# A change to a kernel

A Trainium2 kernel in raw Bass. Each change is traced through the code before it is run; then its result is given, and at the end why.

## The inputs

From the reference program:

~~~python
D_MODEL = 1024
BATCH = 1
SEQ = 1024
DEPTH = 1
PLE_DIM = 256
W_CONV = D_MODEL
CONV_GROUPS = 8
CONV_K = 31
HG_HEAD_DIM = 128
W_HGRN = D_MODEL
HG_HEADS = W_HGRN // HG_HEAD_DIM
W_MIX = W_CONV + W_HGRN
CHUNK = 64
EPS = 1e-6
W_IN_COLS = 3 * W_CONV + 4 * W_HGRN
_first_inputs = first_inputs
_narrow_inputs = first_inputs
Q_BLOCK = 128
MAX_STREAM_OFFSET = 4096
D_RNN = D_MODEL
LRU_BLOCK_W = 256
LRU_BLOCKS = D_RNN // LRU_BLOCK_W
CONV_W = 4
LRU_C = 8.0
MLA_HEADS = 16
V_HEAD = D_MODEL // MLA_HEADS
QK_NOPE = 64
QK_ROPE = 32
QK_HEAD = QK_NOPE + QK_ROPE
Q_LORA = 768
KV_LORA = 256
ROPE_THETA = 10000.0
N_BRANCH = 2
IN_SPLITS = (D_RNN, D_RNN, Q_LORA, KV_LORA, QK_ROPE, N_BRANCH * D_MODEL)
D_IN = sum(IN_SPLITS)
N_GROUPS = 4
EXPERTS_PER_GROUP = 8
N_EXPERTS = N_GROUPS * EXPERTS_PER_GROUP
TOP_K = 2
D_EXPERT = 256
MOE_BLOCK = 128
_drawn_inputs = setup_inputs
def setup_inputs(seed=0):
    out = dict(first_inputs(seed))
    for name, value in second_inputs(seed + 1).items():
        if name != "x":
            out[name + "_2"] = value
    return out
def setup_inputs(seed=0):
    import zlib
    import numpy as np
    out = dict(_drawn_inputs(seed))
    spreads = {}
    factors = {'norm_mix_g_2': 8.0,
     'w_in_2': 2.791,
     'conv_w_2': 22.648,
     'conv_b_2': 64.0,
     'lru_wa_2': 64.0,
     'lru_ba_2': 64.0,
     'lru_wx_2': 64.0,
     'lru_bx_2': 64.0,
     'lru_lambda_2': 64.0,
     'q_a_g_2': 8.0,
     'w_uq_2': 8.0,
     'kv_a_g_2': 8.0,
     'w_ukv_2': 8.0,
     'q_norm_g_2': 8.0,
     'k_norm_g_2': 8.0,
     'w_out_2': 2.752,
     'norm_ffn_g_2': 8.0,
     'router_group_w_2': 6.4,
     'router_group_b_2': 64.0,
     'router_expert_w_2': 6.262,
     'router_expert_b_2': 55.729,
     'w_gate_2': 5.892,
     'w_up_2': 5.533,
     'w_down_2': 5.532}
    for name, (base, spread) in spreads.items():
        noise = np.random.default_rng([zlib.crc32(name.encode()), seed]).standard_normal(out[name].shape)
        drawn = base * np.exp(spread * noise) if base else spread * noise
        out[name] = __import__('jax').numpy.asarray(drawn.astype(out[name].dtype))
    for name, factor in factors.items():
        out[name] = (out[name] * factor).astype(out[name].dtype)
    return out
~~~

## The kernel

This version passes the check below. Parts that the changes do not touch are left out, as marked.

~~~python
from contextlib import ExitStack
import numpy as np
import concourse.bass as bass
from concourse import mybir
from concourse.bass import ds
ALU = mybir.AluOpType
ACT = mybir.ActivationFunctionType
AX = mybir.AxisListType
F32 = mybir.dt.float32
F32R = mybir.dt.float32r
I32 = mybir.dt.int32
U8 = mybir.dt.uint8
# ... lines 13 to 15 left out
NT = T // P
# ... lines 17 to 30 left out
    before = np.triu(np.ones((P, P), np.float32), 1)
# ... lines 32 to 49 left out
def build(nc, a, out):
    ctx = ExitStack()
    with ctx:
# ... lines 53 to 75 left out
        ident, mean, before = square[:, 0, :], square[:, 1, :], square[:, 2, :]
# ... lines 77 to 79 left out
        arena = region("arena", [P, ARENA])
# ... lines 81 to 1026 left out
        NG, GH = 4, 4
        NTILES, NHEADS, NPAIRS = NG * NT, NG * GH, NG * GH // 2
        SCALE = 96 ** -0.5
        VTOK = part(0, (NT, NHEADS, 64))
# ... lines 1031 to 1136 left out
        s_pv = sem("s_pv")
        s_y = sem("s_y")
# ... lines 1139 to 1162 left out
        with nc.Block() as block:
            @block.sync
            def _(sp):
# ... lines 1166 to 1290 left out
                for h in range(NHEADS):
                    if h + 1 < NHEADS:
# ... lines 1293 to 1297 left out
                    if h + 4 < NHEADS:
# ... lines 1299 to 1304 left out
            def _(pe):
# ... lines 1306 to 1480 left out
                        for i, (x, y) in enumerate(passes((LATHI, LATLO), w)):
                            last = pe.matmul(o, x[:, k, m * P:(m + 1) * P], y, start=(k in (0, 6) and i == 0),
                                             stop=(k in (5, 7) and i == 2))
                    last.then_inc(s_qkv, 1)
                def turn_head(h, u):
                    if u == 0:
                        pe.wait_ge(s_qkin[h % 2], 32 * (h // 2) + 32)
                    if h == 0:
                        pe.wait_ge(s_latlo, NT)
                    elif u == 0:
                        pe.wait_ge(s_top, NT * (h - 1) + NT - 1)
                    else:
                        pe.wait_ge(s_toplo, h)
                    for m in range(NT):
                        last = pe.transpose(level(u)[0:96, m * P:(m + 1) * P], QKIN[h % 2][u][:, m, :], ident)
                    last.then_inc(s_turn7, 1)
                def trial(h, i):
                    if i < 2:
                        pe.wait_ge(s_fhi, 2 * h + 2)
                        pe.wait_ge(s_flo, 2 * h + i + 1)
                    else:
                        pe.wait_ge(s_top, NT * h + i - 1)
                    for c0 in range(0, (i + 1) * P, HALF):
                        c1 = min(c0 + HALF, (i + 1) * P)
                        last = pe.matmul(level(i)[:, c0:c1], QFHI[h % 3][0:96, i * P:(i + 1) * P],
                                         KFHI[h % 3][0:96, c0:c1], start=True, stop=True)
                    last.then_inc(s_trial, 1)
                def turn_tops(h):
                    pe.wait_ge(s_top, NT * (h + 1))
                    pe.transpose(PS[0:NT, 6, 0:P], TOPS[h % 2], ident).then_inc(s_topturn, 1)
                def scores(h, k):
                    if k == 0:
                        pe.wait_ge(s_flo, 2 * h + 2)
                        pe.wait_ge(s_toprow, 32 * h + 32)
                        pe.wait_ge(s_edge, min(h, 2) + 1)
                    if h or k >= 2:
                        pe.wait_ge(s_prob, NUNIT * h + k - 1)
                    else:
                        pe.wait_ge(s_qev, NTILES)
                    q0, q1 = queries(k)
                    j, f = UNITS[k][1], h % 3
                    for i, (x, y) in enumerate(passes((KFHI[f], KFLO[f]), (QFHI[f], QFLO[f]))):
                        last = pe.matmul(PS[:, 2 + k % 2, 0:q1 - q0], x[0:97, j * P:(j + 1) * P], y[0:97, q0:q1],
                                         start=(i == 0), stop=(i == 2))
                    last.then_inc(s_score, 1)
                def values(h, k):
                    half, j = UNITS[k]
                    if k == 0:
                        pe.wait_ge(s_vx, h // 2 + 1)
                        pe.wait_ge(s_zero7, 1)
                    if j == 0 and (h or half):
                        pe.wait_ge(s_y, max(2 * h - 1 + half, 0))
                    pe.wait_ge(s_prob, NUNIT * h + k + 1)
                    q0, q1 = queries(k)
                    pe.matmul(PS[:, half, q0 - half * HALF:HALF], VX[h // 2 % 2][:, j, h % 2 * 64:h % 2 * 64 + P],
                              prob_of(h, k)[0][:, 0:q1 - q0], start=(j == 0), stop=(j == 4 * half + 3)
                              ).then_inc(s_pv, 1)
                for m in range(3):
                    turn_latents(m)
                for n in range(NTILES):
                    g, m = divmod(n, NT)
                    project_heads(g, m)
                    if n < 2:
                        for k in ((3, 4), (5, 6, 7))[n]:
                            turn_latents(k)
                    if g == NG - 1:
                        if m == 0:
                            turn_head(0, 0)
                            turn_head(0, 1)
                        if 2 <= m < 6:
                            trial(0, 2 * m - 4)
                            trial(0, 2 * m - 3)
                        if m == 6:
                            turn_tops(0)
                turn_head(1, 0)
                turn_head(1, 1)
                for h in range(NHEADS):
                    scores(h, 0)
                    scores(h, 1)
                    for k in range(NUNIT):
# ... lines 1561 to 1572 stand in the diff
                def weight_hi(b, n):
                    act.wait_ge(s_rland[n % 2], 8 * NX * b + 16 * (n // 2) + 16)
                    w = weight_of(b, n)
                    split_hi(act, w[1][n % 2][:], w[0][n % 2]).then_inc(s_rwhi, 1)
                def evacuate(b, n, more=True):
                    evacuate_one(b, n)
                    if more or n < NX - 2:
                        weight_hi(b + (n + 2) // NX, (n + 2) % NX)
                def evacuate_one(b, n):
                    act.wait_ge(s_rproj, NX * b + n + 1)
                    t, pair, later = n % 2, banks(2 * (n % 2)), not (isinstance(b, int) and b == 0)
                    if n < 2:
                        if later:
                            act.wait_ge(s_xa, 2 * b)
                        act.activation(RPAD[t][:, 3:], pair, ACT.Copy).then_inc(s_revac, 1)
                    elif n >= 6:
                        if later:
                            act.wait_ge(s_sigst[t], 16 * b)
                        act.activation(SIGB[t], pair, ACT.Sigmoid).then_inc(s_revac, 1)
                    else:
                        if later:
                            act.wait_ge(s_mt, 2 * b + t - 1)
                        act.activation((GELU if n < 4 else SIG)[t], pair,
                                       ACT.Gelu_apprx_tanh if n < 4 else ACT.Sigmoid).then_inc(s_revac, 1)
                def lru_gates(b, t):
                    act.wait_ge(s_ri, 2 * b + t + 1)
                    if not (isinstance(b, int) and b == 0):
                        act.wait_ge(s_mt, 2 * b + t - 1)
                    act.activation(REC[t], banks(4), ACT.Sigmoid, bias=col("lru_ba", 2 * b + t))
                    act.activation(INP[t], banks(6), ACT.Sigmoid, bias=col("lru_bx", 2 * b + t)).then_inc(s_riev, 1)
                def block_of(b, more=True):
                    for n in range(3):
                        evacuate(b, n)
                    lru_gates(b, 0)
                    evacuate(b, 3)
                    lru_gates(b, 1)
                    act.wait_ge(s_la, 2 * b + 2)
                    for t in range(2):
                        act.activation(AEXP[t], REC[t], ACT.Exp)
                    for t in range(2):
                        act.activation(THMUL[t], REC[t], ACT.Tanh, scale=-1.0)
                    act.drain()
                    for t in range(2):
                        act.activation(REC[t], THMUL[t], ACT.Ln, bias=one)
                    act.drain()
                    for t in range(2):
                        act.activation(REC[t], REC[t], ACT.Exp, scale=-0.5)
                    for t in range(2):
                        act.activation(THMUL[t], THMUL[t], ACT.Sqrt, scale=2.0).then_inc(s_mroot, 1)
                    for n in range(4, NX):
                        if n == NX - 1 and not more:
                            for k in range(2):
                                stream_hi(act, k, W6RAW, W6HI, s_w6land, s_w6used, s_w6hi)
                        evacuate(b, n, more)
                def upper(n):
                    if n == ND:
                        act.wait_ge(s_yland, 16)
                    split_hi(act, BHI[n // ND][:, n % ND, :], BRANCH[n // ND][:, n % ND, :]).then_inc(s_bhi, 1)
                def gate_weights_hi(k):
                    act.wait_ge(s_pgland, 16 * ND)
                    act.activation(WPGHI[:, k, :], WPG[:, k, :], ACT.Identity, scale=col("pe_norm_g", k)
                                   ).then_inc(s_pghi, 1)
                def turned_hi(m, turned, dst, done):
                    act.wait_ge(turned, m + 1)
                    b = u2_banks(m) if dst is U2HI else 0
                    split_hi(act, dst[:, :, m * P:(m + 1) * P], banks(b).rearrange("p (c t) -> p c t", c=ND)
                             ).then_inc(done, 1)
                def root_of(m, j, ready, count, done):
                    r = slice(m, m + 1)
                    act.wait_ge(ready, count)
                    act.activation(SQUARES[:], HTOK[:, m, :], ACT.Square, accum_out=SUMS[j][:, r])
                    act.drain()
                    act.activation(ROOTS[j][:, r], SUMS[j][:, r], ACT.Sqrt, scale=1.0 / D, bias=eps).then_inc(done, 1)
                def tokens(m):
                    turned_hi(m, s_hturn, NHI, s_nhi)
                    root_of(m, 0, s_h, NT + m + 1, s_root1)
                def gates(m):
                    b = gate_banks(m)
                    act.wait_ge(s_rec1, m + 1)
                    if m:
# ... lines 1653 to 1703 left out
                    if n >= 2 * ND:
                        m = n - 2 * ND
                        act.wait_ge(s_levac, NT + m + 1)
                        square_sum(LAT[:, m, 0:2 * NTHIRD], latfirst[:, m:m + 1])
                for m in range(NT):
                    act.wait_ge(s_levac, 2 * NT + m + 1)
                    square_sum(QC[:, m, 2 * NTHIRD:], latss[:, 0, m:m + 1])
                    square_sum(KVC[:, m, 0:NKV], latss[:, 1, m:m + 1])
                act.nop().then_inc(s_lss, 1)
                def latents_hi(m):
                    act.wait_ge(s_lturn, m + 1)
                    split_hi(act, LATHI[:, :, m * P:(m + 1) * P],
                             banks(4 + 2 * (m % 2)).rearrange("p (c t) -> p c t", c=ND)).then_inc(s_lathi, 1)
                def evacuate_heads(g, m):
                    n = NT * g + m
                    qk, kv = QK[n % NQK], PS[:, 2 + m % 2, :].rearrange("p (h d) -> p h d", h=GH)
                    act.wait_ge(s_qkv, n + 1)
                    if n >= NQK:
                        act.wait_ge(s_qkst[n % 3], 16 * ((n - NQK) // 3 + 1))
                    act.activation(qk[:, 0:GH, :].rearrange("p h d -> p (h d)"), PS[:, m % 2, 0:384], ACT.Identity,
                                   scale=latms[:, 0, m:m + 1])
                    act.activation(qk[:, GH:, 0:64], kv[:, :, 0:64], ACT.Identity, scale=latms[:, 1, m:m + 1])
                    act.activation(VTOK[:, m, GH * g:GH * (g + 1), :], kv[:, :, 64:], ACT.Identity,
                                   scale=latms[:, 1, m:m + 1]).then_inc(s_qev, 1)
                    act.activation(qk[:, GH:, 64:96], KPE[:, m:m + 1, :].to_broadcast([P, GH, NROPE]), ACT.Copy)
                    act.drain()
                    if n >= 2:
                        act.wait_ge(s_qms, n - 1)
                    act.activation(QKSQ[n % 2], qk, ACT.Square).then_inc(s_qsq, 1)
                def head_root(n):
                    act.wait_ge(s_qms, n + 1)
                    v = headss[:, 8 * (n % NT):8 * (n % NT) + 8]
                    act.activation(v, v, ACT.Sqrt).then_inc(s_qroot, 1)
                def features_hi(h, u):
                    act.wait_ge(s_turn7, 2 * h + u + 1)
                    act.activation((QFHI, KFHI)[u][h % 3][0:96, :], level(u)[0:96, :], ACT.Identity,
                                   scale=nope[0:96, u:u + 1]).then_inc(s_fhi, 1)
                def tops_hi(h):
                    act.wait_ge(s_topturn, h + 1)
                    if h:
                        act.wait_ge(s_toprow, 32 * h)
                    split_hi(act, MAXHI[0:NT, :], PS[0:NT, 6, 0:P]).then_inc(s_tophi, 1)
                def exponential(h, k):
                    act.wait_ge(s_score, NUNIT * h + k + 1)
                    dst, free = prob_of(h, k)
                    if free:
                        act.wait_ge(s_pv, free)
                    q0, q1 = queries(k)
                    src, w = PS[:, 2 + k % 2, :], q1 - q0
                    if diagonal(k):
                        act.activation(dst[0:64, 0:64], src[0:64, 0:64], ACT.Exp)
                        act.activation(dst[:, 64:w], src[:, 64:w], ACT.Exp).then_inc(s_prob, 1)
                    else:
                        act.activation(dst[:, 0:w], src[:, 0:w], ACT.Exp).then_inc(s_prob, 1)
                latents_hi(0)
                act.wait_ge(s_lms, 1)
                act.activation(latms, latms, ACT.Sqrt).then_inc(s_lroot, 1)
                latents_hi(1)
                latents_hi(2)
                act.wait_ge(s_lrec, 1)
                act.wait_ge(s_raout, 16)
                for n in range(NTILES):
                    g, m = divmod(n, NT)
                    evacuate_heads(g, m)
                    if n:
                        head_root(n - 1)
                    if n < 2:
                        for k in ((3, 4), (5, 6, 7))[n]:
                            latents_hi(k)
                    if g + 1 < NG:
                        for k in UPS.get(m, ()):
                            up_hi(act, g + 1, k)
                    elif m == 0:
                        features_hi(0, 0)
                        features_hi(0, 1)
                    elif m == 6:
                        tops_hi(0)
                head_root(NTILES - 1)
                features_hi(1, 0)
                features_hi(1, 1)
# ... lines 1784 to 1793 stand in the diff
                    pool.wait_ge(s_rot, n + 1)
                    qk, v = QK[n % NQK], headss[:, 8 * (n % NT):8 * (n % NT) + 8]
                    pool.tensor_tensor(qk, qk, v.rearrange("p (h o) -> p h o", o=1).to_broadcast([P, 2 * GH, 96]),
                                       ALU.mult).then_inc(s_scale7, 1)
                    pool.drain()
                def pair_values(t):
                    if t >= 2:
                        pool.wait_ge(s_pv, 2 * NUNIT * (t - 1))
                    pool.drain()
                    pool.tensor_copy(VX[t % 2][:, :, 0:64], VTOK[:, :, 2 * t, :])
                    pool.drain()
                    pool.tensor_copy(VX[t % 2][:, :, 128:192], VTOK[:, :, 2 * t + 1, :]).then_inc(s_vx, 1)
                    pool.drain()
                def edge(f):
                    pool.memset(KFHI[f][96:97, :].bitcast(F32), -1.0)
                    pool.drain()
                    pool.memset(KFLO[f][96:97, :].bitcast(F32), 0.0).then_inc(s_edge, 1)
                    pool.drain()
                def merge(t):
                    pool.wait_ge(s_y, 4 * t + 4)
                    pool.wait_ge(s_sigland[t % 2], 16 * (t // 2 + 1))
                    y = YB[t % 2]
                    pool.tensor_tensor(y, y, SIG1[t % 2], ALU.mult)
                    if t == 0:
                        pool.wait_ge(s_raland, 16)
                    pool.drain()
                    pool.tensor_tensor(RA[:, t, :], RA[:, t, :], y, ALU.add).then_inc(s_merged, 1)
                    pool.drain()
                pool.wait_ge(s_lss, 1)
                for v in PDIAG:
                    pool.memset(v[64:P, 0:64], 0.0)
                    pool.drain()
                pool.nop().then_inc(s_zero7, 1)
                for n in range(NTILES):
                    scale_heads(n)
                    if n == NT * (NG - 1):
                        pool.memset(VX[0][:, :, 64:128], 1.0)
                        pair_values(0)
                        edge(0)
                pool.wait_ge(s_qkv, NTILES)
                edge(1)
                edge(2)
                pool.memset(VX[1][:, :, 64:128], 1.0)
                pair_values(1)
                for t in range(NPAIRS):
                    merge(t)
                    if t + 2 < NPAIRS:
                        pair_values(t + 2)
            @block.vector
            def _(dve):
                def weight_lo(b, n):
                    dve.wait_ge(s_rwhi, NX * b + n + 1)
                    hold(dve)
                    w = weight_of(b, n)
                    split_lo(dve, w[2][n % 2][:], w[0][n % 2], w[1][n % 2][:]).then_inc(s_rwlo, 1)
                def body(b, more):
                    for t in range(2):
                        j = 2 * b + t
                        weight_lo(b, 2 + t)
                        dve.wait_ge(s_revac, NX * b + t + 1)
                        hold(dve)
                        dve.tensor_scalar(XA[t], RPAD[t][:, 0:T], col("conv_w_2", j, 0), col("conv_b_2", j),
                                          ALU.mult, ALU.add)
                        for k in range(1, 4):
                            dve.drain()
                            last = dve.scalar_tensor_tensor(XA[t], RPAD[t][:, k:k + T], col("conv_w_2", j, k),
                                                            XA[t], ALU.mult, ALU.add)
                        last.then_inc(s_xa, 1)
                    weight_lo(b, 4)
                    for t in range(2):
                        dve.wait_ge(s_riev, 2 * b + t + 1)
                        hold(dve)
                        dve.tensor_scalar(REC[t], REC[t], crec[:, ds(2 * b + t, 1)], None,
                                          ALU.mult).then_inc(s_la, 1)
                        dve.tensor_tensor(INP[t], INP[t], XA[t], ALU.mult)
                    weight_lo(b, 5)
                    for t in range(2):
                        dve.drain()
                        dve.wait_ge(s_mroot, 2 * b + t + 1)
                        dve.tensor_tensor(INP[t], INP[t], THMUL[t], ALU.mult)
# ... lines 1874 to 2033 left out
                            gain = GAINS[:, u:u + 1, 64 + 16 * k:80 + 16 * k].to_broadcast([P, NT, 16])
                            for dst, table in ((COSG, COS), (SING, SIN)):
                                dve.tensor_tensor(dst[:, :, u, 16 * k:16 * k + 16], table, gain, ALU.mult)
                dve.memset(nope, 1.0).then_inc(s_ones6, 1)
                for n in range(3 * ND):
                    stream_lo(dve, n, W6RAW, W6HI, W6LO, s_w6hi, s_w6lo)
                    if n % ND == 0 and n:
                        latents(n // ND - 1)
                    if n == 3:
                        dve.wait_ge(s_sigst[1], 16 * NB)
                        rotary_tables()
                    if 9 <= n < 17:
                        up_lo(dve, 0, n - 9)
                    if n == 18:
                        rotary_gains()
                latents(2)
                def latents_lo(m):
                    dve.wait_ge(s_lathi, m + 1)
                    split_lo(dve, LATLO[:, :, m * P:(m + 1) * P],
                             banks(4 + 2 * (m % 2)).rearrange("p (c t) -> p c t", c=ND),
                             LATHI[:, :, m * P:(m + 1) * P]).then_inc(s_latlo, 1)
                dve.drain()
                dve.tensor_copy(KPE, KVC[:, :, NKV:NKV + NROPE])
                dve.wait_ge(s_lss, 1)
                dve.tensor_tensor(latss[:, 0], latss[:, 0], latfirst, ALU.add)
                dve.drain()
                dve.tensor_scalar(latms[:, 0], latss[:, 0], 1.0 / NQ, EPS, ALU.mult, ALU.add)
                dve.tensor_scalar(latms[:, 1], latss[:, 1], 1.0 / NKV, EPS, ALU.mult, ALU.add)
                dve.drain()
                dve.nop().then_inc(s_lms, 1)
                latents_lo(0)
                dve.wait_ge(s_lroot, 1)
                dve.reciprocal(latms, latms).then_inc(s_lrec, 1)
                latents_lo(1)
                latents_lo(2)
                def head_sums(n):
                    v = headss[:, 8 * (n % NT):8 * (n % NT) + 8]
                    dve.wait_ge(s_qsq, n + 1)
                    if n >= NT:
                        dve.wait_ge(s_scale7, n - NT + 1)
                    dve.tensor_reduce(v, QKSQ[n % 2], AX.X, ALU.add)
                    dve.drain()
                    dve.tensor_scalar(v, v, 1.0 / 96, EPS, ALU.mult, ALU.add).then_inc(s_qms, 1)
                def rotate(n):
                    m, qk = n % NT, QK[n % NQK]
                    x = qk.rearrange("p (u h) d -> p u h d", u=2)[:, :, :, 64:96]
                    for k, table in enumerate((COSG, SING)):
                        dve.tensor_tensor(ROT[k], x, table[:, m].rearrange("p u (o d) -> p u o d", o=1)
                                          .to_broadcast([P, 2, GH, NROPE]), ALU.mult)
                    dve.drain()
                    dve.tensor_tensor(x[:, :, :, 0:16], ROT[0][:, :, :, 0:16], ROT[1][:, :, :, 16:32], ALU.subtract)
                    dve.tensor_tensor(x[:, :, :, 16:32], ROT[1][:, :, :, 0:16], ROT[0][:, :, :, 16:32], ALU.add)
                def head_scales(n):
                    v = headss[:, 8 * (n % NT):8 * (n % NT) + 8]
                    dve.wait_ge(s_qroot, n + 1)
                    dve.reciprocal(v, v)
                    dve.drain()
                    dve.tensor_scalar(v[:, 0:GH], v[:, 0:GH], SCALE, None, ALU.mult)
                    dve.drain()
                    dve.nop().then_inc(s_rot, 1)
                def features_lo(h, u):
                    dve.wait_ge(s_fhi, 2 * h + u + 1)
                    dve.scalar_tensor_tensor((QFLO, KFLO)[u][h % 3][0:96, :], level(u)[0:96, :], nope[0:96, u:u + 1],
                                             (QFHI, KFHI)[u][h % 3][0:96, :].bitcast(F32), ALU.mult, ALU.subtract
                                             ).then_inc(s_flo, 1)
                def largest(h, i):
                    s, w = level(i), (i + 1) * P
                    if i == 0 and h >= 2:
                        dve.wait_ge(s_topturn, h - 1)
                    dve.wait_ge(s_trial, NT * h + i + 1)
                    dve.memset(s[0:64, w - 64:w], -1e30)
                    dve.drain()
                    dve.tensor_reduce(TOPS[h % 2][:, i:i + 1], s[:, 0:w], AX.X, ALU.max).then_inc(s_top, 1)
                def tops_lo(h):
                    dve.wait_ge(s_tophi, h + 1)
                    if h:
                        dve.wait_ge(s_toprow, 32 * h)
                    split_lo(dve, MAXLO[0:NT, :], PS[0:NT, 6, 0:P], MAXHI[0:NT, :]).then_inc(s_toplo, 1)
                def normalize(h, half):
                    t, at, sums = h // 2, h % 2 * 64, 64 - h % 2 * 64
                    dve.wait_ge(s_pv, NUNIT * h + (NUNIT if half else 4))
                    if h % 2 == 0 and half == 0 and t >= 2:
                        dve.wait_ge(s_merged, t - 1)
                    dve.reciprocal(SUMREC[at:at + 64, :], PS[sums:sums + 64, half, :])
                    dve.drain()
                    dve.tensor_tensor(YB[t % 2][at:at + 64, half * HALF:(half + 1) * HALF], PS[at:at + 64, half, :],
                                      SUMREC[at:at + 64, :], ALU.mult).then_inc(s_y, 1)
                for n in range(NTILES):
                    g, m = divmod(n, NT)
                    head_sums(n)
                    rotate(n)
                    if n:
                        head_scales(n - 1)
                    if n < 2:
                        for k in ((3, 4), (5, 6, 7))[n]:
                            latents_lo(k)
                    if g + 1 < NG:
                        for k in UPS.get(m, ()):
                            up_lo(dve, g + 1, k)
                    if n == NT * (NG - 1) - 1:
                        features_lo(0, 0)
                        features_lo(0, 1)
                    if g == NG - 1:
                        if m < 4:
                            largest(0, 2 * m)
                            largest(0, 2 * m + 1)
                        if m == 5:
                            tops_lo(0)
                head_scales(NTILES - 1)
                features_lo(1, 0)
                features_lo(1, 1)
                for h in range(NHEADS):
# ... lines 2146 to 2157 stand in the diff
                        features_lo(h + 2, 1)
                dve.drain()
                normalize(NHEADS - 1, 1)
        retire(s_held, s_w8)
        BIG = 1e30
        NS = NE + 1
        NOVER = NBLK - NE
        h2_dram = nc.dram_tensor("h2_dram", [NT, P, D], F32).ap()
        list_dram = nc.dram_tensor("list_dram", [NOVER * P + 2 * T, 1], I32).ap()
        W8HI, MHI = rounded("W8HI", "arena", 0, [P, ND, D]), rounded("MHI", "arena", 8 * T, [P, ND, T])
        W8LO, MLO = rounded("W8LO", "RB", 0, [P, ND, D]), rounded("MLO", "RA", 0, [P, ND, T])
        XNT = [part((16 + k) * T, (ND, P)) for k in range(2)]
        XN = [RC[:, m, :] for m in range(6)] + [part((23 + k) * T, (T,)) for k in range(2)]
        FFN_G = part(18 * T, (T,))
        R = [part(20 * T + 256 * k, (NT, NE)) for k in range(3)]
        EARLY = part(19 * T + 704, (NT, NE))
        PICKS = part(20 * T + 768, (2, NT, NE))
        PRODUCT = part(20 * T + 1280, (2, NT, NE))
        WROUTE = part(22 * T, (ND, NGRP + NE))
        BROUTE = part(22 * T + 288, (NGRP + NE,))
        LOGITS = part(22 * T + 328, (NT, NGRP + NE))
        EXPERT = part(22 * T + 616, (NE,))
        BLOCKAT = part(22 * T + 648, (NOVER,))
        PARK = part(22 * T + 664, (2, NT))
        IDX, RANKU, BASE, OVER, AWAY, QUEUE = (part(22 * T + 688 + 16 * k, (2, NT)) for k in range(6))
        GMAX, GIDX, PTOP, V1, V2, W1 = (part(22 * T + 784 + 8 * k, (NT,)) for k in range(6))
        EARLIER = part(22 * T + 832, (NE,))
        ENDS = part(22 * T + 864, (NE,))
        STARTS = part(22 * T + 896, (NE,))
        PADDED = part(22 * T + 928, (NE,))
        GGRP, GGRP2 = (part(22 * T + 960 + 32 * k, (NT, NGRP)) for k in range(2))
        OFBLOCK = part(19 * T, (NOVER, NE))
        BLKF = part(19 * T + 512, (NOVER,))
        SLOTF = part(19 * T + 544, (NE,))
        SLOTAT = part(19 * T + 576, (NE,))
        CHOSEN = [small[:, 216 + 8 * k:224 + 8 * k] for k in range(2)]
        ONES = sb("ONES", [P, P])
        ROWX = sb("ROWX", [P, 2, NT], I32)
        ROWI = sb("ROWI", [P, 2, NT], I32)
        LISTROW = sb("LISTROW", [P, 2, NT], I32)
        PARKI = sb("PARKI", [P, 2, NT], I32)
        COUNTI = sb("COUNTI", [P, NE], I32)
        BLKI = sb("BLKI", [P, NOVER], I32)
        USEDI = sb("USEDI", [P, 1], I32)
        SLOTI = sb("SLOTI", [P, NE], I32)
        LISTI = sb("LISTI", [P, NOVER], I32)
        TOKS = sb("TOKS", [P, 1], I32)
        def slots(where, k, n):
            if where == "arena":
                return part(k * T, (n * T,))
            return {"RA": RA, "RB": RB, "RC": RC}[where][:, k:k + n, :].rearrange("p a t -> p (a t)")
        HOMES = ("RB", 0), ("RA", 0), ("arena", 0), ("arena", 6), ("RC", 0)
        NRW = len(HOMES)
        GURAW = [slots(w, k, 4).rearrange("p (u k n) -> p u k n", u=2, k=ND) for w, k in HOMES]
        GULO = [rounded(f"GULO{n}", w, k * T, [P, 2, ND, 256]) for n, (w, k) in enumerate(HOMES)]
        DOWN = [slots(w, k + 4, 2).rearrange("p (k n) -> p k n", k=2) for w, k in HOMES]
        GUHI = [rounded(f"GUHI{k}", "arena", (12 + 4 * k) * T, [P, 2, ND, 256]) for k in range(2)]
        XB = [RB[:, 6, :], RB[:, 7, :], RA[:, 6, :]]
        XTHI = [rounded("XTHI0", "RA", 7 * T, [P, ND, P]), rounded("XTHI1", "RC", 6 * T, [P, ND, P])]
        XTLO = [rounded("XTLO0", "arena", 24 * T, [P, ND, P]), rounded("XTLO1", "SQUARES", 0, [P, ND, P])]
        XTF = RA[:, 7, :].rearrange("p (k t) -> p k t", k=ND)
        HB = [part(23 * T + 512 * k, (512,)) for k in range(2)]
        HT = [RC[:, 7, 256 * k:256 * (k + 1)].rearrange("p (k t) -> p k t", k=2) for k in range(2)]
        YB = [part((20 + k) * T, (T,)) for k in range(2)]
        H2 = [RC[:, m, :] for m in range(6)] + [RB[:, k, :] for k in range(2)]
        YGATH = [part(k * T, (T,)) for k in range(2 * NT)]
        out_rows = out.rearrange("o (m p) d -> p (o m) d", p=P)
        wg_t = a["w_gate_2"].rearrange("o e (p k) n -> p (o e) (k n)", k=ND)
        wu_t = a["w_up_2"].rearrange("o e (p k) n -> p (o e) (k n)", k=ND)
        wd_t = a["w_down_2"].rearrange("o e (p k) n -> p (o e) (k n)", k=2)
        s_wr = sem("s_wr")
        s_x1land = sem("s_x1land")
        s_mhi = sem("s_mhi")
        s_mlo = sem("s_mlo")
        s_w8hi = sem("s_w8hi")
        s_w8lo = sem("s_w8lo")
        s_h2p = sem("s_h2p")
        s_h2 = sem("s_h2")
        s_h2st = [sem(f"s_h2st{k}") for k in range(2)]
        s_ss = sem("s_ss")
# ... lines 2238 to 2868 left out
~~~

## The check

Each version is built for the chip and then run in the instruction-level simulator with its race detector on. The run must end, and the outputs must be finite and agree with the reference within bounds. A version can fail by a data race, a semaphore race, a deadlock, NaN or inf, wrong values, a read of memory that it has not written, or a refusal by the build. The simulator fills memory that was never written with NaN and refuses most reads of bytes that still belong to an earlier tile. The race detector takes semaphore waits and drains, with what follows from them, as order. Queue order serves between TensorE's matmuls and transposes, except in the row-tile case below; on another engine it does not order a compute instruction's write after an earlier compute instruction's read, whatever the distance. It also counts as data races, when nothing orders them, two engines on one PSUM bank and 32-partition quadrant, reads included; two matmuls from different row tiles of one tiling mode into one bank and quadrant; and two Pool instructions in which different Q7 cores both read or both write the same 16 partitions, the cores being counted from each operand's start partition. A wait on an engine's compute instruction covers its earlier compute instructions. Most reads of SBUF or PSUM bytes last written under another tensor's name are refused, padding included.

## Change 1, to the kernel above

~~~diff
--- before.py
+++ after.py
@@ -1561,12 +1561,13 @@
                         if k + 2 < NUNIT:
                             scores(h, k + 2)
                         if h + 1 < NHEADS:
-                            if k < NT:
-                                trial(h + 1, k)
-                            if k == NT:
+                            if k < 4:
+                                trial(h + 1, 2 * k)
+                                trial(h + 1, 2 * k + 1)
+                            if k == 6:
                                 turn_tops(h + 1)
-                        if h + 2 < NHEADS and 9 <= k < 11:
-                            turn_head(h + 2, k - 9)
+                        if h + 2 < NHEADS and 7 <= k < 9:
+                            turn_head(h + 2, k - 7)
                         values(h, k)
             @block.scalar
             def _(act):
@@ -1784,10 +1785,10 @@
                 for h in range(NHEADS):
                     for k in range(NUNIT):
                         exponential(h, k)
-                        if k == NT and h + 1 < NHEADS:
+                        if k == 7 and h + 1 < NHEADS:
                             tops_hi(h + 1)
-                        if k >= 10 and h + 2 < NHEADS:
-                            features_hi(h + 2, k - 10)
+                        if 8 <= k < 10 and h + 2 < NHEADS:
+                            features_hi(h + 2, k - 8)
             @block.gpsimd
             def _(pool):
                 def scale_heads(n):
@@ -2146,12 +2147,10 @@
                     if h:
                         normalize(h - 1, 1)
                     if h + 1 < NHEADS:
-                        for i in range(5):
+                        for i in range(NT):
                             largest(h + 1, i)
                     normalize(h, 0)
                     if h + 1 < NHEADS:
-                        for i in range(5, NT):
-                            largest(h + 1, i)
                         tops_lo(h + 1)
                     if h + 2 < NHEADS:
                         features_lo(h + 2, 0)
~~~

### Trace

1. The diff, hunk by hunk.
- Hunk 1, PE loop: `trial(h+1, ·)` goes from one per trip (k = 0..7) to two per trip (k = 0..3); `turn_tops(h+1)` moves from k = 8 to k = 6; `turn_head(h+2, u)` from k = 9, 10 to k = 7, 8. Touches `level(0/1)`, `PS[0:NT, 6, 0:P]`, TOPS, QFHI/KFHI, s_trial, s_top, s_topturn, s_toplo, s_turn7, s_qkin.
- Hunk 2, ACT loop: `tops_hi(h+1)` moves from k = 8 to k = 7; `features_hi(h+2, u)` from k = 10, 11 to k = 8, 9. Touches MAXHI, QFHI/KFHI[(h+2)%3], s_tophi, s_fhi.
- Hunk 3, DVE loop: all eight `largest(h+1, i)` now precede `normalize(h, 0)`. Touches s_top, s_y, s_pv.

2. Constants. T = 1024 gives NT = 8. `stop=(j == 4*half+3)` and `s_pv >= NUNIT*h + 4` for half 0 give four units in half 0 and eight in half 1, so NUNIT = 12. The definition of `level` is left out. The waits in `trial` (`s_top >= NT*h+i-1`, i.e. `largest(h, i-2)` done) fit two alternating buffers, and `turn_head(h, 1)` waiting on s_toplo fits level(1) overlapping bank 6. Every semaphore keeps its sequence of increments; only the interleaving changes.

3. Can the double trials deadlock? PE at h = 0, k = 0: scores(0,2), trial(1,0), trial(1,1), values(0,0). The trials wait `s_fhi >= 4` and `s_flo >= 3, 4`, met by the prologue `features_hi/lo(1, ·)`. At k = 1, trial(1,2) waits s_top >= 9 (largest(1,0)) and trial(1,3) waits s_top >= 10 (largest(1,1)). At k = 3, trial(1,7) waits s_top >= 14 (largest(1,5)). DVE runs largest(1,0..7) back to back, each waiting `s_trial >= NT*h+i+1`, with no normalize between them. largest(1,0) has no s_topturn wait; largest(2,0) needs s_topturn >= 1, given in the prologue. For h >= 1, DVE first runs normalize(h-1, 1), waiting s_pv >= 12h, which PE gave at the end of head h-1. The chain advances.

4. The move of `normalize(h, 0)`. It waits s_pv >= 12h+4, from values(h,3) at k = 3, after trial(h+1,7). Its increment takes s_y to 2h+1. values(h,4) (half 1, j = 0) waits `s_y >= 2h`, which normalize(h-1,1) supplies; values(h+1,0) waits s_y >= 2h+1, and normalize(h,0) depends only on PE work up to k = 3. Its `s_merged >= t-1` wait depends on s_y from earlier heads. No cycle forms. SUMREC: normalize(h-1,1) reads it and normalize(h,0) rewrites it; the `dve.drain()` in each `largest` lies between them. For h = 15 no `largest` runs in either version, and the rows differ only if `at` differs: normalize(14,1) uses rows 0:64, normalize(15,0) rows 64:128. Disjoint.

5. `turn_tops(h+1)` at k = 6 waits `s_top >= NT*(h+2)`: all eight `largest` are finished, so TOPS[(h+1)%2] is complete and DVE's last access to level(1) precedes the write to bank 6. The previous readers of bank 6, tops_hi(h)/tops_lo(h), are covered by the wait `s_toplo >= h+1` in turn_head(h+1, 1), earlier on PE. features_hi/lo(h+1,1) are covered by the waits of trial(h+1,1). TOPS rewrite by largest(h+3,0) waits s_topturn >= h+2, unchanged.

6. `tops_hi(h+1)` at ACT k = 7 waits s_topturn >= h+2 and `s_toprow >= 32(h+1)`. PE before turn_tops at k = 6 issues scores(h,8), which waits s_prob >= 12h+7, i.e. exponential(h,6). ACT completes that before k = 7. The s_toprow count was already waited for by scores(h,0) (`32h+32`). Both waits are satisfiable, and the MAXHI rewrite stays behind the DMA that read it.

7. `turn_head(h+2, 0)` at k = 7 waits s_qkin and `s_top >= NT*(h+1)+7`, covering largest(h+1,6), the last reader of level(0). The SP code behind s_qkin is left out; its increments are unchanged, and the printed lines show only `if h + 1` and `if h + 4` branches. scores(h,9) ahead of it needs s_prob >= 12h+8, exponential(h,7), which precedes tops_hi in ACT order. Then values(h,7) needs the same count.

8. `turn_head(h+2, 1)` at k = 8 waits `s_toplo >= h+2`, tops_lo(h+1). PE first issues scores(h,10), waiting for exponential(h,8), s_prob >= 12h+9. ACT reaches it after tops_hi(h+1), satisfied by step 6; it needs scores(h,8), issued at k = 6. tops_lo(h+1) follows normalize(h,0) on DVE and waits s_tophi >= h+2. All met. The write to level(1) is ordered after ACT's read through s_tophi and DVE's read through s_toplo. ACT and DVE on bank 6 are likewise ordered by s_tophi.

9. `features_hi(h+2, 0)` at ACT k = 8 waits s_turn7 >= 2h+5 (PE k = 7); `features_hi(h+2, 1)` at k = 9 waits s_turn7 >= 2h+6 (PE k = 8), whose prerequisites end at exponential(h,8). PE k = 9 issues scores(h,11), needing exponential(h,9), which precedes features_hi(h+2,1). exponential(h,10) then needs scores(h,10), already issued. No cycle.

10. Write-after-read on the feature slots. features_hi(h+2) writes rows 0:96 of slot (h+2)%3 = (h-1)%3, last read by scores(h-1, ·) and trial(h-1, ·). It waits on turn_head(h+2, u), issued on PE after all of them; the check counts a wait on an engine's compute instruction as covering its earlier compute instructions, and the Trainium skill, "TensorE: Matmul & The Clock Gate", states that matmuls complete in program order. DVE's earlier read of QFHI in features_lo(h-1) is ordered through trial's s_flo waits. Row 96 of QFHI, apparently written by the s_toprow DMAs for head h+1 into slot (h+1)%3, is another slot, and its SP waits are left out. They can now be met earlier, at ACT k = 7, still after scores(h-2), the slot's last readers, by way of s_topturn.

11. Level reuse in the next head. trial(h+2, 0/1) waits `s_fhi >= 2h+6` and `s_flo >= 2h+5+i`, so both evacuations of each level precede the overwrite. trial(h+1,2k+1) writes level(1) while DVE reads level(0); that overlap existed for consecutive trials before and is repeated in the prologue pairing `trial(0, 2m-4)`, `trial(0, 2m-3)`; the s_top wait closes reuse of the same level.

12. Last trips. h = 14: trials, turn_tops(15), tops_hi(15) run; turn_head and features_hi are skipped. h = 15: none. Totals: s_trial 128, s_top 128, s_fhi 32, s_turn7 32, as before. No semaphore has a new producer, no tile or operand is new.

13. Weighing. No deadlock, race or changed arithmetic follows from the printed lines. The riskiest new access is the earlier transpose into level(1) at k = 8 over bank 6, closed by `pe.wait_ge(s_toplo, h)`; next is the earlier `features_hi` write, closed by `act.wait_ge(s_turn7, 2*h+u+1)`. The remaining risk lies in the unprinted SP loop, where the s_qkin loads could depend on later progress. The version is expected to pass.

Verdict before the run: it passes the check (chance of passing: 88 in 100).

### Result

The version failed with a data race.

~~~text
RaceCondition: Single-core race (core 0)
WRITE(arena) without proper synchronization with prior op READ(arena) which is DVE instruction #1728, but this WRITE is only synchronized with DVE instructions through #1727.
Prior Instruction I-17575 : DVE TensorTensor out=[dt.float32@arena_set+24064:[[25600, 64], [1, 512]]] in=[dt.float32@PS_set:[[4096, 64], [1, 512]], dt.float32@arena_set+20480:[[25600, 64], [1, 512]]] op=AluOpType.mult  update:S[s_y]++1
Current Instruction I-17580 : DVE Reciprocal wait:S[s_pv]>=180 out=[dt.float32@arena_set+20480:[[25600, 64], [1, 512]]] in=[dt.float32@PS_set+262656:[[4096, 64], [1, 512]]] 
~~~

## Trying a fix

The Reciprocal waits `s_pv` >= 180 = 12*15 and reads bank 1 from partition 64: `normalize(14, 1)`. It overwrites rows 0:64 of SUMREC, arena offset 20480, which DVE instruction #1728, the multiply of `normalize(14, 0)`, reads; order reaches only #1727. Moving `largest(h + 1, 5..7)` ahead of `normalize(h, 0)` took their drains from between the halves. For h <= 13, `features_lo(h + 2, 1)` restores order: `s_fhi`, `s_turn7` and `s_toplo` lead back to `tops_lo(h + 1)`, after the multiply. At h = 14 it is skipped, and PE first waits for `s_y` >= 29 in `values(15, 0)`, after the `s_pv` increment to 180. A repair needs order between the halves; a drain before `normalize(h - 1, 1)` gives it and keeps all eight `largest` calls together.

~~~diff
--- before.py
+++ after.py
@@ -2146,4 +2146,5 @@
                 for h in range(NHEADS):
                     if h:
+                        dve.drain()
                         normalize(h - 1, 1)
                     if h + 1 < NHEADS:
~~~

The drain follows the multiply of `normalize(h - 1, 0)` and precedes the Reciprocal of the second half for every head through 14; head 15 already has the final drain. It changes no count or space and waits only for earlier DVE work, so it adds no cycle. The opposite order, second half then next first half, keeps the `largest` drains, or disjoint rows at the end. A later race in left-out SP code remains possible but unlikely. Chance of passing: 93 in 100.

The patched version passed the check.

The run confirms that the added drain clears the reported pair and that no other fault shows in the check; the patched version was not run on a chip. The order is real and all of the change stays. The drain is needed only in the trip h = 15, but stands in every trip from 1; one drain after `tops_lo(h + 1)`, which was not run, would also part the halves.

## Why change 1 failed

The check's rule decides: on DVE, queue order does not order a write after an earlier read. Before the change, the `dve.drain()` in each of three `largest` calls supplied it.

Likely only the checker objects (not run on a chip). The Trainium skill, "VectorE: DVE Perf Modes", models an instruction whose PSUM input changes start quadrant, as this one does from 0 to 2, as held until earlier ones finish.

The trace in hindsight. Step 4 examined the right buffer but the wrong pair: "SUMREC: normalize(h-1,1) reads it and normalize(h,0) rewrites it; the `dve.drain()` in each `largest` lies between them." Its first half is false as to the rows, though the drains do lie between those two calls for h ≤ 14. With `at = h % 2 * 64`, neighbouring heads always use disjoint rows, as the step itself noted for h = 14 and 15.

The pair that shares rows is `normalize(h, 0)` followed by `normalize(h, 1)`, and no step visited it, although the diff deletes `for i in range(5, NT):` from exactly between them.

Step 12 ran h = 14 and recorded that `turn_head` and `features_hi` are skipped, but it checked only semaphore totals. Writing out the DVE order there (`normalize(14, 0)`, `tops_lo(15)`, `normalize(14, 1)`) would have shown no drain and no wait returning through another engine. All these lines are printed except the body of `split_lo`, and the message rules out a drain there.

Step 13 is therefore false where it says "No deadlock, race or changed arithmetic follows from the printed lines" and places the remaining risk in the unprinted SP loop. The patched version passed with that loop untouched.

To carry over. When calls are moved out from between two uses of one scratch buffer on one engine other than TensorE, list the drains and waits that leave with them, and pair each write with the previous read of the same rows. Check the pair on the last trips too, where guarded blocks such as `h + 2 < NHEADS` drop out and take their indirect ordering along.
